# A change to a kernel

A Trainium2 kernel in raw Bass. Each change is traced through the code before it is run; then its result is given, and at the end why.

## The inputs

From the reference program:

~~~python
D_MODEL = 1024
BATCH = 1
SEQ = 512
DEPTH = 1
EPS = 1e-6
MLA_HEADS = 8
MLA_Q_LORA = 256
MLA_KV_LORA = 256
MLA_NOPE = 64
MLA_ROPE = 32
MLA_V = 64
MLA_QK = MLA_NOPE + MLA_ROPE
MLA_W = MLA_HEADS * MLA_V
ROPE_THETA = 10000.0
Q_BLOCK = 128
DN_HEADS = 8
DN_DK = 64
DN_DV = 64
DN_KW = DN_HEADS * DN_DK
DN_VW = DN_HEADS * DN_DV
DN_CONV = 5
DN_CHUNK = 64
MEM_TOKENS = 256
MEM_HEADS = 4
MEM_HD = 128
MEM_W = MEM_HEADS * MEM_HD
N_BRANCH = 3
D_FF = -(-8 * D_MODEL // (3 * 256)) * 256
IN_SIZES = (MLA_Q_LORA, MLA_KV_LORA, MLA_ROPE,
            DN_KW, DN_KW, DN_VW, DN_VW,
            2 * DN_HEADS, 2 * DN_HEADS,
            MEM_W,
            N_BRANCH * D_MODEL)
IN_COLS = sum(IN_SIZES)
kernel_name = "hybrid_mla_gdn_mem_encoder"
_drawn_inputs = setup_inputs
def setup_inputs(seed: int = 0) -> dict:
    key = jax.random.key(seed)
    ks = iter(jax.random.split(key, 40))
    f32 = jnp.float32
    nrm = lambda shape, fan_in: jax.random.normal(next(ks), shape, f32) * (fan_in ** -0.5)
    gain = lambda shape: 1.0 + 0.02 * jax.random.normal(next(ks), shape, f32)
    L = DEPTH
    x = jax.random.normal(next(ks), (BATCH, SEQ, D_MODEL), f32)
    mem = jax.random.normal(next(ks), (BATCH, MEM_TOKENS, D_MODEL), f32)
    positions = (jnp.arange(SEQ, dtype=jnp.int32)[None, :]
                 + jax.random.randint(next(ks), (BATCH, 1), 0, 4096, dtype=jnp.int32))
    a_log = jnp.log(jax.random.uniform(next(ks), (L, 2, DN_HEADS), f32, 1.0, 16.0))
    dt = jnp.exp(jax.random.uniform(next(ks), (L, 2, DN_HEADS), f32,
                                    float(np.log(1e-3)), float(np.log(1e-1))))
    dt_bias = dt + jnp.log(-jnp.expm1(-dt))
    return {
        "x": x,
        "mem": mem,
        "positions": positions,
        "norm_mix": gain((L, D_MODEL)),
        "w_in": nrm((L, D_MODEL, IN_COLS), D_MODEL),
        "mla_q_norm": gain((L, MLA_Q_LORA)),
        "mla_w_uq": nrm((L, MLA_Q_LORA, MLA_HEADS * MLA_QK), MLA_Q_LORA),
        "mla_kv_norm": gain((L, MLA_KV_LORA)),
        "mla_w_ukv": nrm((L, MLA_KV_LORA, MLA_HEADS * (MLA_NOPE + MLA_V)), MLA_KV_LORA),
        "dn_conv": nrm((L, DN_CONV, 2 * DN_KW + DN_VW), DN_CONV),
        "dn_a_log": a_log,
        "dn_dt_bias": dt_bias,
        "dn_out_norm": gain((L, DN_DV)),
        "mem_norm": gain((L, D_MODEL)),
        "mem_w_kv": nrm((L, D_MODEL, 2 * MEM_W), D_MODEL),
        "w_branch_mla": nrm((L, MLA_W, D_MODEL), MLA_W),
        "w_branch_dn": nrm((L, DN_VW, D_MODEL), DN_VW),
        "w_branch_mem": nrm((L, MEM_W, D_MODEL), MEM_W),
        "w_out": nrm((L, D_MODEL, D_MODEL), D_MODEL),
        "norm_ffn": gain((L, D_MODEL)),
        "ffn_w_gate_up": nrm((L, D_MODEL, 2 * D_FF), D_MODEL),
        "ffn_w_down": nrm((L, D_FF, D_MODEL), D_FF),
        "final_norm": gain((D_MODEL,)),
    }
def setup_inputs(seed=0):
    import zlib
    import numpy as np
    out = dict(_drawn_inputs(seed))
    spreads = {}
    factors = {'norm_mix': 4.131,
     'mla_q_norm': 21.451,
     'mla_kv_norm': 23.465,
     'dn_out_norm': 24.93,
     'mem_norm': 29.369,
     'norm_ffn': 13.97,
     'final_norm': 22.575}
    for name, (base, spread) in spreads.items():
        noise = np.random.default_rng([zlib.crc32(name.encode()), seed]).standard_normal(out[name].shape)
        drawn = base * np.exp(spread * noise) if base else spread * noise
        out[name] = __import__('jax').numpy.asarray(drawn.astype(out[name].dtype))
    for name, factor in factors.items():
        out[name] = (out[name] * factor).astype(out[name].dtype)
    return out
~~~

## The kernel

This version passes the check below. Parts that the changes do not touch are left out, as marked.

~~~python
from contextlib import ExitStack
import concourse.bass as bass
from concourse import mybir
import numpy as np
F32 = mybir.dt.float32
F32R = mybir.dt.float32r
BF16 = mybir.dt.bfloat16
I32 = mybir.dt.int32
ALU = mybir.AluOpType
ACT = mybir.ActivationFunctionType
AX = mybir.AxisListType
P = 128
SEQ, D = 512, 1024
NT, KD = SEQ // P, D // P
# ... lines 15 to 17 left out
H, NOPE, ROPE, DV = 8, 64, 32, 64
QK = NOPE + ROPE
LORA = 256
MH, MHD = 4, 128
DK = 64
TAPS = 5
CT = 12
D_FF = 2816
NF = D_FF // P
NP = NF // 2
# ... lines 28 to 48 left out
CW = 288
# ... lines 50 to 70 left out
def weight_blocks(w_in, w_uq, w_ukv, w_mem, w_br, w_out, w_gu):
    def rows(w, c0, n, k0=0, k=KD):
# ... lines 73 to 82 left out
    for i, (k0, k) in enumerate(MV_PARTS):
# ... lines 84 to 99 left out
def psum_uses():
    uses, count, ring = {}, [0] * 8, {}
    def use(key, bank):
        uses[key] = (bank, count[bank])
        count[bank] += 1
    def turn(key, banks):
        n = ring.get(banks, 0)
        ring[banks] = n + 1
        use(key, banks[n % len(banks)])
    low, high, every = (0, 1, 2, 3), (4, 5, 6, 7), tuple(range(8))
# ... lines 110 to 115 left out
    for cb in range(2):
        for t in range(NT):
            turn(("c", cb, t), low)
        for k in range(4):
            turn(("memT", 4 * cb + k), high)
    for k in range(4):
        turn(("cT", k), high)
    for h in range(MH):
        turn(("mq", h), low)
    turn(("gc",), high)
    use(("gtot",), 4)
    for h in range(MH):
        turn(("mk", h), low)
    for m in range(NM):
        use(("mv", m), 6 + m)
    def attention(name, heads, score_banks):
        for n in range(NT * heads):
            turn((name, "S", n), score_banks)
        for n in range(NT * heads):
            turn((name, "PT", n), (4, 5))
        for t in range(NT):
            turn((name, "O", t), (6, 7))
    attention("mem", MH, (0, 1, 2))
    for t in range(NT):
        turn(("mem", "oT", t), (3,))
    def heads(which, t):
        for g in range(2):
            turn((which, t, g), high)
    for t in range(NT):
        turn(("uqA", t), low)
# ... lines 146 to 168 stand in the diff
        turn(("Db", kind, g, p), banks)
    def both(kind, g, banks=high):
        for d in range(2):
            turn((kind, g, d), banks)
    def pairs(kind, g, d, banks):
        for p in range(2):
            turn((kind, g, d, p), banks)
    for n in range(NT * H):
        if n % H == 2 and n > H:
            turn(("mla", "oT", n // H - 1), turning)
        if PREP0 <= n < VALUES0:
            g, i = divmod(n - PREP0, 5)
            if i < 2:
                decay("L", g, i, turning)
            elif i == 2:
                both("kbt", g, turning)
            else:
                pairs("G", g, i - 3, turning)
    for g in range(NT):
        last = g - 1
        for p in range(2):
            turn(("X1", g, p), turning)
# ... lines 191 to 247 left out
def hybrid_encoder_kernel(nc, tables, x, mem, positions, norm_mix, w_in, mla_q_norm, mla_w_uq, mla_kv_norm,
# ... lines 249 to 255 left out
    uses = psum_uses()
# ... lines 257 to 259 left out
    RAW = 3
    ctx = ExitStack()
    with ctx:
        ctx.enter_context(nc.allow_non_contiguous_dma(reason="positions and small vectors, loaded once"))
        base = (nc.sbuf_base + 31) // 32 * 32
        top = [base]
# ... lines 266 to 272 left out
        KB = 1024
        ident = put("ident", [P, P])
# ... lines 275 to 282 left out
        top[0] = max(top[0], shared + 4 * KB)
# ... lines 284 to 291 left out
        cos = put("cos", [P, NT, ROPE // 2])
        sin = put("sin", [P, NT, ROPE // 2])
        lhs_rows = at("lhs_rows", [P, 2, P], F32R, top[0])
        krot = put("krot", [P, 2 * NT, 32])
        warm = put("warm", [P, 8])
        block_in = at("block_in", [P, 256], F32, top[0])
        rope_k = put("rope_k", [P, 4, NT * ROPE // 2])
# ... lines 299 to 310 left out
        w_raw = [at(f"w_raw{i}", [P, 2048], F32, ring + 8 * KB * i) for i in range(RAW)]
        w_hi = [at(f"w_hi{i}", [P, 2048], F32R, ring + 8 * KB * (RAW + i)) for i in range(2)]
        w_lo = [at(f"w_lo{i}", [P, 2048], F32R, ring + 8 * KB * (RAW + 2 + i)) for i in range(2)]
# ... lines 314 to 318 left out
        def v(name, shape, kb, dt=F32):
            return at(name, shape, dt, v0 + int(kb * KB))
# ... lines 321 to 328 left out
        rope_t = v("rope_t", [P, 3, NT * ROPE // 2], 52)
        cT_hi = v("cT_hi", [P, 4, SEQ], 48, F32R)
        cT_lo = v("cT_lo", [P, 4, SEQ], 56, F32R)
        c_tok = v("c_tok", [P, NT, 2 * CW], 32)
        c7_raw = v("c7_raw", [P, 2 * CW], 24)
        c7_hi = v("c7_hi", [P, 2 * CW], 26.25, F32R)
        c7_lo = v("c7_lo", [P, 2 * CW], 28.5, F32R)
        v_mla = v("v_mla", [P, NT, 512], 64)
# ... lines 337 to 346 left out
        qT = v("qT", [QK, H, SEQ], 72)
        kT = v("kT", [QK, H, SEQ], 88)
        qk_tok = v("qk_tok", [P, 2, H * QK], 24)
        rope_x = at("rope_x", [P, 4, 128], F32, v0 + 30 * KB)
        k_tok = v("k_tok", [P, NT, 512], 32)
# ... lines 352 to 357 stand in the diff
        state_g = v("state_g", [P, 2, 4, P], 20)
        scaled = [v("scaled0", [P, 512], 104), v("scaled1", [P, 512], 24)]
# ... lines 360 to 364 left out
        LT = [in_ring(f"LT{i}", [P, 2, 4, P], kb) for i, kb in enumerate((32, 36, 16, 0))]
# ... lines 366 to 369 left out
        Zcomp = in_ring("Zcomp", [P, NT, H, BLOCK], 20)
# ... lines 371 to 376 left out
        block_n = nc.dram_tensor("block_n", (NT, H, P // BLOCK, BLOCK, BLOCK), F32, kind="Internal").ap()
        w_sum = nc.dram_tensor("w_sum", (D_FF, D), F32, kind="Internal").ap()
        block_x = nc.dram_tensor("block_x", (NT, H, P // BLOCK, BLOCK, BLOCK), F32, kind="Internal").ap()
# ... lines 380 to 384 left out
        part = v("part", [P, 2, SEQ], 44)
# ... lines 386 to 399 left out
        psum = ctx.enter_context(nc.psum_tensor("psum", [P, 8, 512], F32))
        def sem(name):
            return ctx.enter_context(nc.semaphore(name))
        bank_full = [sem(f"bank_full{i}") for i in range(8)]
        bank_free = [sem(f"bank_free{i}") for i in range(8)]
        w_landed = [sem(f"w_landed{i}") for i in range(RAW)]
        w_hi_done, w_lo_done, w_part_used = sem("w_hi_done"), sem("w_lo_done"), sem("w_part_used")
# ... lines 407 to 434 left out
        c7_rounded = sem("c7_rounded")
        c7_split = sem("c7_split")
# ... lines 437 to 445 stand in the diff
        dg_g = sem("dg_g")
        gc_ready = sem("gc_ready")
# ... lines 448 to 487 left out
        dw_landed = [sem(f"dw_landed{i}") for i in range(RAW)]
# ... lines 489 to 498 left out
        def bank(key, parts=P, cols=512):
            return psum[0:parts, uses[key][0], 0:cols]
        def claim(pe, key):
            b, n = uses[key]
            if n > 0:
                pe.wait_ge(bank_free[b], n)
        def filled(eng, key):
            b, n = uses[key]
            eng.wait_ge(bank_full[b], n + 1)
        def released(eng, key):
            b, n = uses[key]
            eng.wait_ge(bank_free[b], n + 1)
        def full(key):
            return bank_full[uses[key][0]]
        def free(key):
            return bank_free[uses[key][0]]
        def consumed(eng, n):
# ... lines 516 to 522 stand in the diff
                filled(eng, last)
            else:
                eng.wait_ge(w_part_used, parts_before[n] + 1)
# ... lines 526 to 531 stand in the diff
            return wview(w_lo, index[name])
        def heads(ap, n=DK):
            return ap.unsqueeze(2).broadcast_to([P, ap.shape[1], n])
        def four(ap):
            return ap.unsqueeze(1).broadcast_to([P, 4, ap.shape[1]])
        def f32(ap):
            return ap.bitcast(F32)
        NB = len(blocks)
        def step_in(s):
            return (w_hi[(NB + s) % 2], w_lo[(NB + s) % 2], a_hi[s % 3], a_lo[s % 3])
# ... lines 542 to 551 left out
        def units_of(s):
            return [slice(2, 3), slice(0, 2)] if s == STEPS - 1 else [slice(0, factors(s))]
        tile_of = lambda g, d: g if d == 0 else NT - 1 - g
        HALVES = [(slice(0, 64), slice(64, P)), (slice(64, P), slice(0, 64))]
# ... lines 556 to 562 left out
        def _(sp):
# ... lines 564 to 592 left out
            for n, (name, sources, k, width) in enumerate(blocks):
# ... lines 594 to 605 left out
                if n == 5:
                    last_rows = w_in[0][(KD - 1) * P:KD * P, :]
                    sp.dma_start(c7_raw[:, 0:32], last_rows[:, C_AB:C_AB + 32]).then_inc(c7_landed, 16)
                    sp.dma_start(c7_raw[:, 32:2 * CW], last_rows[:, C_Q:C_Q + 544]).then_inc(c7_landed, 16)
                if n >= RAW:
                    sp.wait_ge(w_lo_done, n - RAW + 1)
                at_col = 0
                dst = w_raw[n % RAW][:, 0:k * width].rearrange("p (k n) -> p k n", k=k)
                if n == 0:
                    sp.dma_start(dst[:, 0:k // 2, :], sources[0][:, 0:k // 2, :]).then_inc(first_landed, 16)
                    sp.dma_start(dst[:, k // 2:k, :], sources[0][:, k // 2:k, :]).then_inc(w_landed[0], 32)
                    continue
                for s in sources:
                    c = s.shape[2]
                    sp.dma_start(dst[:, :, at_col:at_col + c], s).then_inc(w_landed[n % RAW], 32 // len(sources))
                    at_col += c
            upper, lower = (slice(0, D_FF // 2), slice(D_FF // 2, D_FF))
            left, right = slice(0, 512), slice(512, D)
# ... lines 624 to 627 left out
            for s in range(STEPS):
                if s < RAW:
                    sp.wait_ge(w_lo_done, NB - RAW + 1 + s)
                else:
                    sp.wait_ge(dw_lo, s - RAW + 1)
# ... lines 633 to 647 left out
                sp.dma_start(ot[t][:, right], y_out[t][:, right]).then_inc(out_stored, 16)
            sp.wait_ge(out_stored, 16 * (NT + 2))
        @block.gpsimd
# ... lines 651 to 656 stand in the diff
            half = slice(KD // 2 * 256, KD * 256)
            pool.wait_ge(w_hi_done, 1)
            pool.tensor_tensor(w_lo[0][:, half], w_raw[0][:, half], f32(w_hi[0][:, half]), ALU.subtract).then_inc(w_lo_done, 1)
# ... lines 660 to 662 left out
            pool.dma_start(freq[:, :], tables[:, NC:NC + ROPE // 2]).then_inc(consts_landed, 16)
            pool.dma_start(rowsel[:, :], tables[:, NC + ROPE // 2:NC + ROPE // 2 + 10]).then_inc(consts_landed, 16)
# ... lines 665 to 667 left out
            for u in range(2):
                pool.dma_start(onorm[u * DV:(u + 1) * DV, :],
# ... lines 670 to 676 left out
            def rotate(xh, n, cb, sb, scratch, done, count, to=None):
                w = ROPE // 2
                t = [scratch[:, i, 0:n * w].rearrange("p (h w) -> p h w", w=w) for i in range(4)]
                lo_, hi_ = xh[:, :, 0:w], xh[:, :, w:2 * w]
                to = xh if to is None else to
                for dst, half, table in ((t[0], lo_, cb), (t[1], hi_, sb), (t[2], lo_, sb)):
                    link_n[0] += 1
                    pool.tensor_tensor(dst, half, table, ALU.mult).then_inc(pool_done, 1)
                link(pool.tensor_tensor(t[3], hi_, cb, ALU.mult))
                link(pool.tensor_tensor(to[:, :, 0:w], t[0], t[1], ALU.subtract))
                pool.tensor_tensor(to[:, :, w:2 * w], t[2], t[3], ALU.add).then_inc(done, 1)
                pool.wait_ge(done, count)
            pool.wait_ge(c7_rounded, 1)
# ... lines 690 to 696 stand in the diff
                released(pool, ("uqB", t))
                qh = qk_tok[:, t % 2, :].rearrange("p (h n) -> p h n", n=QK)[:, :, NOPE:QK]
                cb, sb = (c[:, t, :].unsqueeze(1).broadcast_to([P, H, ROPE // 2]) for c in (cos, sin))
                rotate(qh, H, cb, sb, rope_x, q_roped, t + 1)
            pool.wait_ge(rstd_dn, 1)
            pool.wait_ge(k_copied_tok, NT)
# ... lines 703 to 709 stand in the diff
                    if g > 0:
                        filled(pool, ("kbt", g - 1, d))
                    pool.tensor_tensor(kb_tok[:, d, :].rearrange("p (h n) -> p h n", n=DK),
                                       k_tok[:, t, :].rearrange("p (h n) -> p h n", n=DK),
                                       heads(neg_beta[:, col(t, d):col(t, d) + 8]), ALU.mult).then_inc(kb_ready, 1)
# ... lines 715 to 733 left out
            def eliminate(k):
                n = BLOCK - 1 - k
                column = blocks[:, :, 0:k, k:k + 1].broadcast_to([P, 2, k, n])
                row = blocks[:, :, k:k + 1, k + 1:BLOCK].broadcast_to([P, 2, k, n])
# ... lines 738 to 759 left out
            def scan_inputs(g):
                for d in range(2):
# ... lines 762 to 765 left out
                    pool.tensor_tensor(rv, v_tok[:, t, :].rearrange("p (h n) -> p h n", n=DV),
                                       heads(dg[:, 3, col(t, d):col(t, d) + 8]), ALU.mult).then_inc(vb_ready, 1)
            def scan_states(g):
                for d in range(2):
                    t = tile_of(g, d)
                    if 0 < g < NT - 1:
                        released(pool, ("KV", g - 1, d))
                        sv, gv = (b[:, d, :, :].rearrange("p j (u n) -> p (j u) n", u=2) for b in (state, state_g))
                        pool.tensor_tensor(gv, sv, heads(egl[:, col(t, d):col(t, d) + 8]), ALU.mult).then_inc(sg_ready, 1)
# ... lines 775 to 828 left out
            def quarter_sum(n):
                part, which = divmod(n, 4)
                size = D_FF // 2 // (SUM_PARTS // 4)
                top = slice(size * part, size * (part + 1))
                low = slice(D_FF // 2 + top.start, D_FF // 2 + top.stop)
# ... lines 834 to 845 left out
            def pair_sums(i):
# ... lines 847 to 849 left out
                pool.tensor_tensor(a(4), a(0), a(3), ALU.subtract).then_inc(act_sums, 1)
                pool.tensor_tensor(a(5), a(1), a(0), ALU.subtract).then_inc(act_sums, 1)
                pool.tensor_tensor(a(6), a(1), a(3), ALU.subtract).then_inc(act_sums, 1)
                pool.wait_ge(act_sums, 5 * i + 3)
                pool.tensor_tensor(a(1), a(2), a(3), ALU.subtract).then_inc(act_sums, 1)
                pool.wait_ge(act_sums, 5 * i + 4)
                pool.tensor_tensor(a(2), a(2), a(0), ALU.subtract).then_inc(act_sums, 1)
# ... lines 857 to 876 left out
        def _(pe):
            def need(name):
                pe.wait_ge(w_lo_done, index[name] + 1)
# ... lines 880 to 883 left out
            def by_feature(key, wname, c0, a_hi, a_lo, n=SEQ, k_n=KD, source=None, m=P):
                claim(pe, key)
                o, c1 = bank(key, m, n), c0 + m
                wh, wl = hi(wname), lo(wname)
                for k in range(k_n):
                    if source:
                        released(pe, (source, k))
                    if wname == ("dn", 0) and c0 == 0 and k == k_n // 2:
                        need(wname)
                    last = product(o, wh[:, k, c0:c1], wl[:, k, c0:c1], a_hi[:, k, 0:n], a_lo[:, k, 0:n],
                                   k == 0, k == k_n - 1)
                last.then_inc(full(key), 1)
            def by_token(key, wname, c0, c1, a_hi, a_lo, t, k_n=KD, k0=0):
                claim(pe, key)
                o = bank(key, P, c1 - c0)
                wh, wl = hi(wname), lo(wname)
                for k in range(k_n):
                    m = product(o, a_hi[:, k0 + k, t * P:(t + 1) * P], a_lo[:, k0 + k, t * P:(t + 1) * P],
                                wh[:, k, c0:c1], wl[:, k, c0:c1], k == 0, k == k_n - 1)
                m.then_inc(full(key), 1)
# ... lines 904 to 910 left out
            pe.transpose(bank(("vec",), P, V_MEM), vrow[0:V_MEM, :], ident[0:V_MEM, 0:V_MEM]).then_inc(full(("vec",)), 1)
# ... lines 912 to 930 left out
            for i in range(6):
# ... lines 932 to 935 left out
                for j in range(2):
                    by_feature(("dn", 2 * i + j), ("dn", i), j * P, hT_hi, hT_lo,
                                   source="hT" if (i, j) == (0, 0) else None)
                    if (i, j) == (0, 0):
                        pe.wait_ge(vec2_landed, 16 * 5)
                        claim(pe, ("vec2",))
                        pe.transpose(bank(("vec2",), P, NV), vrow[:, :], ident[0:NV, 0:NV]).then_inc(full(("vec2",)), 1)
            def latent(cb, t):
                key, tok, cols = ("c", cb, t), slice(t * P, (t + 1) * P), slice(CW * cb, CW * cb + CW)
# ... lines 945 to 990 left out
            def memory_values(n):
                if n == -1:
                    for i, (k0, kn) in enumerate(MV_PARTS):
# ... lines 994 to 996 left out
                        for j in range(NM):
                            key, tok = ("mv", j), slice(j * P, (j + 1) * P)
# ... lines 999 to 1007 left out
            def attention(name, nh, nk, q_of, k_of, v_of, width, beside=lambda n: None):
# ... lines 1009 to 1016 left out
                def turn(n):
                    key = (name, "PT", n)
                    released(pe, (name, "S", n))
                    claim(pe, key)
                    for k in range(nk):
                        m = pe.transpose(bank(key)[:, k * P:(k + 1) * P], p_tok[:, n % 2, k * P:(k + 1) * P], ident[:, :])
                    m.then_inc(full(key), 1)
# ... lines 1024 to 1036 left out
                def rows(t):
# ... lines 1038 to 1040 left out
                    for k in range(4):
                        m = pe.transpose(bank(key)[:, k * P:(k + 1) * P], o_row[:, k * P:(k + 1) * P], ident[:, :])
# ... lines 1043 to 1046 left out
                for n in range(total):
                    turn(n)
# ... lines 1049 to 1052 left out
                    if n % nh == min(2, nh - 1) and n > nh:
                        rows(n // nh - 1)
                    beside(n)
                values(total - 1)
                return rows
# ... lines 1058 to 1061 left out
            for k in range(4):
                released(pe, ("cT", k))
            need(("uq", 0))
# ... lines 1065 to 1073 stand in the diff
                    key = (which, t, g)
                    claim(pe, key)
                    for j in range(4):
                        h = 4 * g + j
                        m = pe.transpose(bank(key, QK)[:, j * P:(j + 1) * P], qk_tok[:, t % 2, h * QK:(h + 1) * QK],
                                         ident[:, :])
                    m.then_inc(full(key), 1)
            def to_tokens(t, pt):
                key = ("tok", t, pt)
                claim(pe, key)
                for j in range(4):
                    m = pe.transpose(bank(key)[:, j * P:(j + 1) * P], dnT[:, 4 * pt + j, t * P:(t + 1) * P], ident[:, :])
                m.then_inc(full(key), 1)
            def turn_rows():
                pe.wait_ge(rowq_ready, 1)
                key = ("rows",)
                claim(pe, key)
                for d in range(2):
                    m = pe.transpose(bank(key)[:, d * P:(d + 1) * P], rowq[:, d, :, :].rearrange("p t r -> p (t r)"), ident[:, :])
                m.then_inc(full(key), 1)
            def turn_keys(k):
                key = ("kT4", k)
                claim(pe, key)
                for t in range(NT):
                    pe.wait_ge(tok_ready, t + 1)
                    m = pe.transpose(bank(key)[:, t * P:(t + 1) * P], k_tok[:, t, k * P:(k + 1) * P], ident[:, :])
                m.then_inc(full(key), 1)
            pe.wait_ge(dnT_ready, CT)
            for t in range(NT):
                up_q(t)
                if t == 0:
# ... lines 1105 to 1128 stand in the diff
                    claim(pe, key)
                    pe.wait_ge(kb_ready, 2 * g + d + 1)
                    for j in range(4):
                        m = pe.transpose(bank(key)[:, j * P:(j + 1) * P], kb_tok[:, d, j * P:(j + 1) * P], ident[:, :])
                    m.then_inc(full(key), 1)
            def decay(kind, g, p):
                for d, key in ((0, ("Df", kind, g, p)), (1, ("Db", kind, g, p))):
                    pe.wait_ge(rows_ready, 2 + d)
                    claim(pe, key)
                    q = slice(32 * tile_of(g, d), 32 * tile_of(g, d) + 32)
                    pe.matmul(bank(key), lhs_rows[q, d, :], rhs_rows[q, d, p, :, :].rearrange("p j n -> p (j n)"), start=True,
                              stop=True).then_inc(full(key), 1)
            def pairs(kind, g, d):
# ... lines 1142 to 1146 left out
                for j in range(4):
                    for p in range(2):
                        key = (kind, g, d, p)
                        half = slice(64 * p, 64 * p + 64)
# ... lines 1151 to 1170 left out
            def latent_scores(n):
# ... lines 1172 to 1174 left out
                pe.matmul(bank(key), qT[:, h, t * P:(t + 1) * P], kT[:, h, :], start=True, stop=True).then_inc(full(key), 1)
# ... lines 1176 to 1182 left out
            def latent_values(n):
# ... lines 1184 to 1194 left out
                m.then_inc(full(key) if h0 == H - 2 else pv_pairs, 1)
# ... lines 1196 to 1492 left out
        def _(act):
# ... lines 1494 to 1498 left out
            def A(o, i, f=ACT.Copy, **kw):
                return nc.scalar.activation(o, i, f, **kw)
            def prep(name):
                if name is None:
                    return
                n = index[name]
                act.wait_ge(w_landed[n % RAW], 32 * (n // RAW + 1))
# ... lines 1506 to 1511 stand in the diff
                return blocks[n][0] if n < len(blocks) and n != FIRST_AFTER_DN else None
            ssq_n = [0]
            def squares(src, scratch, dst, scale=1.0):
# ... lines 1515 to 1517 left out
                A(scratch, src, ACT.Square, scale=scale, accum_out=dst).then_inc(ssq_ready, 1)
# ... lines 1519 to 1525 left out
            def split_T(key, dst, vec, cols=SEQ):
                filled(act, key)
                A(dst, bank(key, P, cols), scale=vcol[:, vec:vec + 1]).then_inc(split_hi, 1)
            act.dma_start(ident[:, :], tables[:, 0:P]).then_inc(vec_landed, 16)
# ... lines 1530 to 1542 left out
            def first_weights(k0, landed, target, done):
                act.wait_ge(landed, target)
                c = slice(k0 * 256, (k0 + KD // 2) * 256)
                A(w_hi[0][:, c], w_raw[0][:, c]).then_inc(done, 1)
# ... lines 1547 to 1575 left out
            for cb in range(2):
                prep(after(("c", cb)))
                for t in range(NT):
                    key = ("c", cb, t)
                    filled(act, key)
                    A(c_tok[:, t, CW * cb:CW * cb + CW], bank(key, P, CW)).then_inc(c_copied, 1)
# ... lines 1582 to 1594 left out
            A(sin[:, :, :].rearrange("p t w -> p (t w)"), rope_t[:, 0, :], ACT.Sin).then_inc(rope_ready, 1)
            A(cos[:, :, :].rearrange("p t w -> p (t w)"), rope_t[:, 1, :], ACT.Sin).then_inc(rope_ready, 1)
# ... lines 1597 to 1654 left out
            act.wait_ge(kr_roped, 1)
            attention("mem", MH, NM, 0, oT_mem, memory_values)
            prep(("ukv", 0))
            out_T("mem", NT - 1, oT_mem)
            def heads_T(which, dst, t, ready):
                for g in range(2):
                    key = (which, t, g)
                    filled(act, key)
                    ins = A(dst[:, 4 * g:4 * g + 4, t * P:(t + 1) * P], bank(key, QK).rearrange("p (h n) -> p h n", h=4))
                    ins.then_inc(free(key), 1)
            for t in range(NT):
                if t >= 2:
                    filled(act, ("qT", t - 2, 1))
                for key, c0, c1 in ((("uqA", t), 0, 512), (("uqB", t), 512, 768)):
                    filled(act, key)
                    ins = A(qk_tok[:, t % 2, c0:c1], bank(key, P, c1 - c0), scale=QK ** -0.5)
                    ins.then_inc(free(key), 1)
                for pt in range(2):
                    key = ("tok", t, pt)
                    filled(act, key)
                    if pt == 1:
                        A(k_tok[:, t, :], bank(key)).then_inc(k_copied_tok, 1)
# ... lines 1677 to 1706 stand in the diff
            def turned_keys(g):
                for d in range(2):
                    key = ("kbt", g, d)
# ... lines 1710 to 1818 left out
            for t in range(NT):
                if t >= 2:
                    act.wait_ge(sq_ready, 2 * NT + t - 1)
                A(square2[:, t % 2, :], o_tok[:, t, :], ACT.Square).then_inc(o_squared, 1)
# ... lines 1823 to 1835 left out
            for c in range(4):
# ... lines 1837 to 1848 left out
                for j in range(2):
                    act.wait_ge(merge_sum, 2 * c + j + 1)
                    A(mT_hi[:, 2 * c + j, :], part[:, j, :]).then_inc(merge_hi, 1)
# ... lines 1852 to 1871 left out
            def step_rounded(s):
                wh, _, _, _ = step_in(s)
# ... lines 1874 to 1880 left out
            def acts_rounded(s):
                if s < STEPS:
                    _, _, ah, _ = step_in(s)
# ... lines 1884 to 1938 left out
        def _(dve):
# ... lines 1940 to 1944 left out
            def tt(o, a, b, op):
                return dve.tensor_tensor(o, a, b, op)
            def prep(name):
                if name is None:
                    return
# ... lines 1950 to 1955 stand in the diff
                n = index[name] + 1
                return blocks[n][0] if n < len(blocks) and n != FIRST_AFTER_DN else None
# ... lines 1958 to 1961 left out
            def rsqrt(which, cols, width, dst, t=0, done=None, begun=False):
                if not begun:
                    mean_squares(cols, width)
                root_of(which, cols, dst, t, done)
            def root_of(which, cols, dst, t=0, done=None):
# ... lines 1967 to 1976 left out
                ins = times(dst, root, tmp)
# ... lines 1978 to 2003 left out
            tt(w_lo[0][:, half], w_raw[0][:, half], f32(w_hi[0][:, half]), ALU.subtract).then_inc(first_lo, 1)
            for k in range(KD):
                split_T(k, ("hT", k), hT_hi[:, k, :], hT_lo[:, k, :], V_MIX + k)
            dve.wait_ge(w_lo_done, 1)
# ... lines 2008 to 2085 left out
            def attention(name, nh, nk, pv_before, beside=lambda n: None):
                cols = nk * P
                width = 512 // nh
                def top(n):
# ... lines 2090 to 2104 left out
                def divide(t):
# ... lines 2106 to 2112 left out
                    ins = tt(o_row[:, :].rearrange("p (h n) -> p h n", n=width),
                             bank(key).rearrange("p (h n) -> p h n", n=width), heads(rinv[:, t % 2, 0:nh], width), ALU.mult)
                    ins.then_inc(free(key), 1)
                top(0)
                for n in range(NT * nh):
                    if n + 1 < NT * nh:
                        top(n + 1)
# ... lines 2120 to 2135 left out
            tt(dg[:, 5, :], dg[:, 1, :], dg[:, 0, :], ALU.subtract).then_inc(gc_ready, 1)
            def query_weights(n):
                if n == -1:
                    prep(("mkv", 4))
# ... lines 2140 to 2151 stand in the diff
            dve.wait_ge(gc_ready, 2)
            filled(dve, ("mem", "oT", NT - 1))
            by_dir = lambda a: a.rearrange("p (t d h) -> p d t h", d=2, h=8)
# ... lines 2155 to 2157 left out
            for d in range(2):
                dve.tensor_copy(rowq[:, d, :, 0:8], gc_top[:, d])
                tt(rowq[:, d, :, 8:16], gc_all[:, d], gc_top[:, d], ALU.subtract)
                dve.tensor_scalar(rowq[:, d, :, 16:24], gc_top[:, d], -1.0, None, ALU.mult)
                link(tt(rowq[:, d, :, 24:32], gc_top[:, d], gc_all[:, d], ALU.subtract))
            dve.wait_ge(nb_ready, 1)
# ... lines 2164 to 2195 stand in the diff
                ins.then_inc(free(key), 1)
                released(dve, key)
            def rows_spread(d):
                ins = tt(rhs_rows[:, d, :, :, :].rearrange("p u j n -> p (u j) n"), row_mid[:, d, :].unsqueeze(1).broadcast_to([P, 8, P]),
                         rowsel[:, 2:10].unsqueeze(2).broadcast_to([P, 8, P]), ALU.mult)
                ins.then_inc(rows_ready, 1)
            def gap(kind, g, p):
# ... lines 2203 to 2205 left out
                dve.scalar_tensor_tensor(out=dec[:, p, :, :], in0=quad(key), scalar=0.0, in1=dec[:, p, :, :], op0=ALU.min,
                                         op1=ALU.subtract).then_inc(free(key), 1)
# ... lines 2208 to 2228 left out
            def latent_top(n):
# ... lines 2230 to 2233 left out
                dve.tensor_reduce(smax[:, n % 4:n % 4 + 1], bank(key), AX.X, ALU.max, negate=True).then_inc(max_ready, 1)
            def latent_turned(n):
                key = ("mla", "PT", n)
                filled(dve, key)
                if n >= 4:
                    t, pair = divmod((n - 4) // 2, H // 2)
                    if pair == H // 2 - 1:
                        filled(dve, ("mla", "O", t))
                    else:
                        dve.wait_ge(pv_pairs, t * (H // 2 - 1) + pair + 1)
# ... lines 2244 to 2247 left out
                released(dve, ("mla", "oT", t))
                tt(oT_mla[:, :, t * P:(t + 1) * P], bank(key).rearrange("p (k n) -> p k n", k=4),
                   o_row[:, :].rearrange("p (k n) -> p k n", k=4), ALU.mult).then_inc(free(key), 1)
# ... lines 2251 to 2256 stand in the diff
                if n + 1 < NT * H:
                    latent_top(n + 1)
                beside_attention(n)
                latent_turned(n)
                if h == H - 1:
# ... lines 2262 to 2314 left out
            def scan_values(g):
                for d in range(2):
# ... lines 2317 to 2320 left out
                    tt(vdec[:, d, :].rearrange("p (h n) -> p h n", n=DV), bank(key).rearrange("p (h n) -> p h n", n=DV),
                       heads(edec[:, c:c + 8]), ALU.mult).then_inc(vdec_ready, 1)
# ... lines 2323 to 2342 left out
            def scan_update(g):
                for d in range(2):
# ... lines 2345 to 2348 left out
                    for p in range(2):
                        h = slice(64 * p, 64 * p + 64)
                        src, dst = quad(key)[h, :, h], state[h, d, :, h]
# ... lines 2352 to 2402 left out
            for t in range(NT):
                dve.wait_ge(o_squared, t + 1)
                dve.tensor_reduce(small[:, 0, t * 8:t * 8 + 8], square2[:, t % 2, :].rearrange("p (h n) -> p h n", n=DV),
                                  AX.X, ALU.add).then_inc(sq_ready, 1)
# ... lines 2407 to 2412 left out
            for t in range(NT):
                ov = o_tok[:, t, :].rearrange("p (h n) -> p h n", n=DV)
                tt(ov, ov, heads(rstd[:, 32 + t * 8:32 + t * 8 + 8]), ALU.mult).then_inc(o_norm, 1)
            prep(("gate", 0, 1))
            for b, src in ((0, oT_mla), (2, oT_mem)):
                dve.wait_ge(osplit_hi, 1 + b // 2)
                tt(oT_lo[:, b, :, :], src[:, :, :], f32(oT_hi[:, b, :, :]), ALU.subtract).then_inc(osplit_lo, 1)
# ... lines 2420 to 2429 left out
            tt(oT_lo[:, 1, :, :], oT_dn[:, :, :], f32(oT_hi[:, 1, :, :]), ALU.subtract).then_inc(osplit_lo, 1)
            for c in range(4):
# ... lines 2432 to 2456 left out
                for j in range(2):
                    dve.wait_ge(merge_hi, 2 * c + j + 1)
                    tt(mT_lo[:, 2 * c + j, :], part[:, j, :], f32(mT_hi[:, 2 * c + j, :]), ALU.subtract).then_inc(merge_lo, 1)
# ... lines 2460 to 2487 left out
            def step_difference(s):
                if s < NP:
                    step_landed(dve, s)
                    d = dw[s % 3]
                    tt(d[:, 0, :], d[:, 0, :], d[:, 3, :], ALU.subtract).then_inc(dw_diff, 1)
            def acts_rest(s):
                _, _, ah, al = step_in(s)
                n, first = factors(s), 3 if s < NP else 0
                dve.wait_ge(a_hi_done, s + 1)
                tt(al[:, 0:n, :], acts[:, s % NP, first:first + n, :], f32(ah[:, 0:n, :]), ALU.subtract).then_inc(a_lo_done, 1)
            def step_rest(s):
                wh, wl, _, _ = step_in(s)
                for n, units in enumerate(units_of(s)):
                    c = slice(512 * units.start, 512 * units.stop)
                    dve.wait_ge(dw_hi, s + 1 + n)
                    tt(wl[:, c], dw[s % 3][:, units, :].rearrange("p a b -> p (a b)"), f32(wh[:, c]),
                       ALU.subtract).then_inc(dw_lo, 1)
            for n, f in enumerate(GU_ORDER):
# ... lines 2506 to 2518 left out
                dst = acts[:, f % NP, 0:4, :].rearrange("p (a u) b -> p u a b", u=2)[:, f // NP]
                tt(dst, in_two(gate_act[:, n % 2, :]), in_two(bank(key)), ALU.mult).then_inc(free(key), 1)
# ... lines 2521 to 2611 left out
~~~

## The check

Each version is built for the chip and then run in the instruction-level simulator with its race detector on. The run must end, and the outputs must be finite and agree with the reference within bounds. A version can fail by a data race, a semaphore race, a deadlock, NaN or inf, wrong values, a read of memory that it has not written, or a refusal by the build. The simulator fills memory that was never written with NaN and refuses most reads of bytes that still belong to an earlier tile.

## Change 1, to the kernel above

~~~diff
--- before.py
+++ after.py
@@ -146,23 +146,24 @@
         turn(("uqB", t), low)
         for part in range(2):
             turn(("tok", t, part), high)
+        if t == 0:
+            turn(("kr",), high)
         if t > 1:
             heads("qT", t - 2)
     for t in range(NT):
-        turn(("kvA", t), low)
-        turn(("kvB", t), low)
-        heads("qT" if t < 2 else "kT", (t + 2) % NT)
-        if t >= 2:
-            for u in (2 * t - 4, 2 * t - 3):
-                turn(("tok", u, 2), high)
-    heads("kT", 2)
-    heads("kT", 3)
+        turn(("kn", t), low)
+        if t < 2:
+            heads("qT", t + 2)
+    turning = (2, 3)
+    turn(("rows",), turning)
+    for t in range(NT):
+        turn(("kvV", t), low)
+    for t in range(NT):
+        turn(("tok", t, 2), high)
     for k in range(2):
         turn(("kT4", k), high)
     for k in (2, 3):
         turn(("kT4", k), (6, 7))
-    turning = (2, 3)
-    turn(("rows",), turning)
     attention("mla", H, (0, 1))
     def decay(kind, g, p, banks):
         turn(("Df", kind, g, p), banks)
@@ -352,6 +353,7 @@
         v_tok = v("v_tok", [P, NT, 512], 56)
         o_tok = v("o_tok", [P, NT, 512], 64)
         square2 = v("square2", [P, 2, 512], 88)
+        square_qk = v("square_qk", [P, 2, 512], 64)
         row_mid = v("row_mid", [P, 2, P], 104)
         rowq = v("rowq", [P, 2, NT, 32], 105)
         state = v("state", [P, 2, 4, P], 16)
@@ -437,9 +439,7 @@
         max_ready = sem("max_ready")
         q_roped = sem("q_roped")
         qT_ready = sem("qT_ready")
-        k_copied = sem("k_copied")
-        k_placed = sem("k_placed")
-        kT_ready = sem("kT_ready")
+        k_even = sem("k_even")
         kr_roped = sem("kr_roped")
         dg_x = sem("dg_x")
         dg_e = sem("dg_e")
@@ -516,7 +516,7 @@
             kind, *i = blocks[n][0]
             last = {"dn": lambda: ("dn", 2 * i[0] + 1), "c": lambda: ("c", i[0], NT - 1), "mq": lambda: ("mq", 2 * i[0] + 1),
                     "mkv": lambda: ("mk", 2 * i[0] + 1) if i[0] < 2 else ("mv", NM - 1) if i[0] == 1 + len(MV_PARTS) else None,
-                    "uq": lambda: ("uqB", NT - 1), "ukv": lambda: ("kvB", NT - 1), "z": lambda: ("z", 2 * i[0] + 1),
+                    "uq": lambda: ("uqB", NT - 1), "ukv": lambda: ("kvV", NT - 1), "z": lambda: ("z", 2 * i[0] + 1),
                     "gate": lambda: ("gate", i[0], i[1], 1), "br": lambda: ("br", i[0], i[1], 1),
                     "wo": lambda: ("wo", i[0], NT - 1) if i[1] == 1 else None, "gu": lambda: ("u", i[0])}[kind]()
             if last:
@@ -526,6 +526,12 @@
         def wview(tiles, n):
             k, width = blocks[n][2], blocks[n][3]
             return tiles[n % len(tiles)][:, 0:k * width].rearrange("p (k n) -> p k n", k=k)
+        def keys_and_values(n):
+            raw = w_raw[n % RAW][:, :].rearrange("p (k h n) -> p k h n", k=2, h=H)
+            split = lambda ap, k, u: ap[:, :].rearrange("p (k u h n) -> p k u h n", k=2, u=2, h=H)[:, k, u]
+            for k in range(2):
+                for u, part in enumerate((slice(0, NOPE), slice(NOPE, 128))):
+                    yield raw[:, k, :, part], split(w_hi[n % 2], k, u), split(w_lo[n % 2], k, u)
         def hi(name):
             return wview(w_hi, index[name])
         def lo(name):
@@ -651,6 +657,7 @@
         def _(pool):
             NC = 4 * P + MASKS * P
             pool.memset(warm[:, 0:1], 1.0).then_inc(warm_ready, 1)
+            pool.memset(krot[:, 0:2, :], 0.0)
             for a, r, n in VEC_ROWS[1:]:
                 pool.dma_start(vrow[r:r + n, :], a.rearrange("(r p) -> r p", p=P)).then_inc(vec2_landed, 16)
             pool.dma_start(vrow[V_CONV:NV, :], dn_conv[0].rearrange("j (r p) -> (j r) p", p=P)).then_inc(vec2_landed, 16)
@@ -690,7 +697,7 @@
             pool.tensor_tensor(c7_lo[:, :], c7_raw[:, :], f32(c7_hi[:, :]), ALU.subtract).then_inc(c7_split, 1)
             pool.wait_ge(rope_ready, 2)
             pool.wait_ge(c_copied, 2 * NT)
-            rotate(c_tok[:, :, 2 * CW - ROPE:2 * CW], NT, cos[:, :, :], sin[:, :, :], rope_k, kr_roped, 1, krot[:, 0:NT, :])
+            rotate(c_tok[:, :, 2 * CW - ROPE:2 * CW], NT, cos[:, :, :], sin[:, :, :], rope_k, kr_roped, 1, krot[:, 2:2 + NT, :])
             released(pool, ("mem", "oT", NT - 1))
             for t in range(NT):
                 released(pool, ("uqA", t))
@@ -703,7 +710,7 @@
             for t in range(NT):
                 kv_ = k_tok[:, t, :].rearrange("p (h n) -> p h n", n=DK)
                 pool.tensor_tensor(kv_, kv_, heads(rstd[:, 32 + t * 8:32 + t * 8 + 8]), ALU.mult).then_inc(tok_ready, 1)
-            filled(pool, ("kvB", NT - 1))
+            filled(pool, ("kvV", NT - 1))
             def scale_keys(g):
                 for d in range(2):
                     t = tile_of(g, d)
@@ -1065,9 +1072,17 @@
             def up_q(t):
                 by_token(("uqA", t), ("uq", 0), 0, 512, cT_hi, cT_lo, t, k_n=2)
                 by_token(("uqB", t), ("uq", 0), 512, 768, cT_hi, cT_lo, t, k_n=2)
-            def up_kv(t):
-                by_token(("kvA", t), ("ukv", 0), 0, 512, cT_hi, cT_lo, t, k_n=2, k0=2)
-                by_token(("kvB", t), ("ukv", 0), 512, 1024, cT_hi, cT_lo, t, k_n=2, k0=2)
+            def up_keys(u):
+                by_feature(("kn", u), ("ukv", 0), u * P, cT_hi[:, 2:4], cT_lo[:, 2:4], k_n=2)
+            def up_values(t):
+                by_token(("kvV", t), ("ukv", 0), 512, 1024, cT_hi, cT_lo, t, k_n=2, k0=2)
+            def turn_rotary():
+                key = ("kr",)
+                pe.wait_ge(kr_roped, 1)
+                claim(pe, key)
+                for t in range(NT):
+                    m = pe.transpose(bank(key, QK)[:, t * P:(t + 1) * P], krot[:, t:t + 3, :].rearrange("p a b -> p (a b)"), ident[:, :])
+                m.then_inc(full(key), 1)
             def head_T(which, t, ready):
                 pe.wait_ge(ready, t + 1)
                 for g in range(2):
@@ -1105,24 +1120,26 @@
                     turn_out(NT - 1)
                 for pt in range(2):
                     to_tokens(t, pt)
+                if t == 0:
+                    turn_rotary()
                 if t > 1:
                     head_T("qT", t - 2, q_roped)
             need(("ukv", 0))
+            for u in range(NT):
+                up_keys(u)
+                if u < 2:
+                    head_T("qT", u + 2, q_roped)
+            turn_rows()
             for t in range(NT):
-                up_kv(t)
-                if t < 2:
-                    head_T("qT", t + 2, q_roped)
-                else:
-                    head_T("kT", t - 2, k_placed)
-                    for u in (2 * t - 4, 2 * t - 3):
-                        to_tokens(u, 2)
-            head_T("kT", 2, k_placed)
-            turn_rows()
-            head_T("kT", 3, k_placed)
+                up_values(t)
+            for t in range(NT):
+                to_tokens(t, 2)
             for k in range(2):
                 turn_keys(k)
             released(pe, ("qT", NT - 1, 1))
-            released(pe, ("kT", NT - 1, 1))
+            for t in range(NT):
+                released(pe, ("kn", t))
+                released(pe, ("kvV", t))
             def scaled_keys(g):
                 for d in range(2):
                     key = ("kbt", g, d)
@@ -1506,6 +1523,11 @@
                 if n >= 2:
                     consumed(act, n - 2)
                 size = blocks[n][2] * blocks[n][3]
+                if name == ("ukv", 0):
+                    for raw, top, _ in keys_and_values(n):
+                        ins = A(top, raw)
+                    ins.then_inc(w_hi_done, 1)
+                    return
                 A(w_hi[n % 2][:, 0:size], w_raw[n % RAW][:, 0:size]).then_inc(w_hi_done, 1)
             def after(name):
                 n = index[name] + 1
@@ -1677,30 +1699,27 @@
                     n = 2 * t + pt
                     if n >= 2:
                         act.wait_ge(sq_ready, n - 1)
-                    A(square2[:, n % 2, :], bank(key), ACT.Square).then_inc(free(key), 1)
+                    A(square_qk[:, n % 2, :], bank(key), ACT.Square).then_inc(free(key), 1)
                 if t > 1:
                     heads_T("qT", qT, t - 2, qT_ready)
             root("qk", small[:, 2, :], small[:, 1, :])
             act.wait_ge(sq_ready, 2 * NT)
+            for u in range(NT):
+                key = ("kn", u)
+                filled(act, key)
+                A(kT[0:NOPE, 2 * u, :], bank(key, NOPE)).then_inc(k_even, 1)
+                if u < 2:
+                    heads_T("qT", qT, u + 2, qT_ready)
             for t in range(NT):
-                for i, nm in enumerate(("kvA", "kvB")):
-                    key = (nm, t)
-                    filled(act, key)
-                    kvh = bank(key).rearrange("p (h n) -> p h n", n=128)
-                    A(v_mla[:, t, 256 * i:256 * i + 256].rearrange("p (h n) -> p h n", n=DV),
-                      kvh[:, :, NOPE:128]).then_inc(k_copied, 1)
-                if t < 2:
-                    heads_T("qT", qT, t + 2, qT_ready)
-                else:
-                    heads_T("kT", kT, t - 2, kT_ready)
-            heads_T("kT", kT, 2, kT_ready)
+                key = ("kvV", t)
+                filled(act, key)
+                A(v_mla[:, t, :], bank(key)).then_inc(free(key), 1)
             def exp_tables():
                 A(warm[:, 7:8], warm[:, 0:1], ACT.Exp)
             def turned_normed(k):
                 key = ("kT4", k)
                 filled(act, key)
                 A(dnT[:, 4 + k, :], bank(key)).then_inc(free(key), 1)
-            heads_T("kT", kT, 3, kT_ready)
             for k in range(2):
                 turned_normed(k)
             exp_tables()
@@ -1950,6 +1969,11 @@
                 n = index[name]
                 size = blocks[n][2] * blocks[n][3]
                 dve.wait_ge(w_hi_done, n + 1)
+                if name == ("ukv", 0):
+                    for raw, top, rest in keys_and_values(n):
+                        ins = tt(rest, raw, f32(top), ALU.subtract)
+                    ins.then_inc(w_lo_done, 1)
+                    return
                 tt(w_lo[n % 2][:, 0:size], w_raw[n % RAW][:, 0:size], f32(w_hi[n % 2][:, 0:size]),
                    ALU.subtract).then_inc(w_lo_done, 1)
             def after(name):
@@ -2140,12 +2164,21 @@
                     prep(("uq", 0))
             attention("mem", MH, NM, 0, query_weights)
             prep(("ukv", 0))
+            def rotary_rows(hs, last=False):
+                key = ("kr",)
+                filled(dve, key)
+                for h in hs:
+                    ins = dve.tensor_copy(kT[NOPE:QK, h, :], psum[NOPE:QK, uses[key][0], :])
+                if last:
+                    ins.then_inc(free(key), 1)
             for t in range(NT):
+                if t < 2:
+                    rotary_rows(range(4 * t, 4 * t + 4), last=t == 1)
                 for pt in range(2):
                     n = 2 * t + pt
                     released(dve, ("tok", t, pt))
                     dve.tensor_reduce(small[:, 0, pt * 32 + t * 8:pt * 32 + t * 8 + 8],
-                                      square2[:, n % 2, :].rearrange("p (h n) -> p h n", n=DK), AX.X,
+                                      square_qk[:, n % 2, :].rearrange("p (h n) -> p h n", n=DK), AX.X,
                                       ALU.add).then_inc(sq_ready, 1)
             dve.wait_ge(sq_ready, 2 * NT)
             mean_squares(slice(0, 64), 1.0)
@@ -2164,32 +2197,17 @@
             tt(neg_bexp[:, :], neg_beta[:, :], dg[:, 4, :], ALU.mult).then_inc(rowq_ready, 1)
             rsqrt("qk", slice(0, 64), 1.0, rstd[:, :], begun=True)
             dve.tensor_scalar(rstd[:, 0:32], rstd[:, 0:32], DK ** -0.5, None, ALU.mult).then_inc(rstd_dn, 1)
-            dve.wait_ge(kr_roped, 1)
-            for t in range(NT):
-                if t < 2:
-                    filled(dve, ("qT", t + 2, 1))
-                else:
-                    filled(dve, ("kT", t - 2, 1))
-                dst = qk_tok[:, t % 2, :].rearrange("p (h n) -> p h n", n=QK)
-                for i, nm in enumerate(("kvA", "kvB")):
-                    key = (nm, t)
-                    dve.wait_ge(k_copied, 2 * t + i + 1)
-                    dve.tensor_copy(dst[:, 4 * i:4 * i + 4, 0:NOPE],
-                                    bank(key).rearrange("p (h n) -> p h n", n=128)[:, :, 0:NOPE]).then_inc(free(key), 1)
-                kr = krot[:, t:t + 1, :].broadcast_to([P, H, ROPE])
-                dve.tensor_copy(dst[:, :, NOPE:QK], kr).then_inc(k_placed, 1)
-                for u in (2 * t - 4, 2 * t - 3) if t >= 2 else ():
-                    key = ("tok", u, 2)
-                    filled(dve, key)
-                    if u == 0:
-                        filled(dve, ("kvB", NT - 1))
-                    dve.tensor_copy(v_tok[:, u, :], bank(key)).then_inc(free(key), 1)
+            for u in range(NT):
+                key = ("kn", u)
+                filled(dve, key)
+                dve.wait_ge(k_even, u + 1)
+                dve.tensor_copy(kT[0:NOPE, 2 * u + 1, :], psum[NOPE:P, uses[key][0], :]).then_inc(free(key), 1)
             def quad(key):
                 return bank(key).rearrange("p (h n) -> p h n", h=4)
             def rows_split():
                 key = ("rows",)
                 filled(dve, key)
-                dve.wait_ge(k_placed, NT)
+                released(dve, ("kr",))
                 two = bank(key, P, 2 * P).rearrange("p (d n) -> p d n", d=2)
                 dve.tensor_scalar(lhs_rows[:, :, :], two, rowsel[:, 0:1], rowsel[:, 1:2], ALU.mult, ALU.add).then_inc(rows_ready, 1)
                 ins = dve.tensor_scalar(row_mid[:, :, :], two, rowsel[:, 1:2], rowsel[:, 0:1], ALU.mult, ALU.add)
@@ -2251,6 +2269,12 @@
             rows_split()
             for d in range(2):
                 rows_spread(d)
+            for t in range(NT):
+                key = ("tok", t, 2)
+                filled(dve, key)
+                if t == 0:
+                    filled(dve, ("kvV", NT - 1))
+                dve.tensor_copy(v_tok[:, t, :], bank(key)).then_inc(free(key), 1)
             latent_top(0)
             for n in range(NT * H):
                 t, h = divmod(n, H)
~~~

### Trace

1. Hunks in order.
   - PSUM table: `("kr",)` is added to `high`. `kn` and `kvV` replace `kvA`/`kvB` in `low`. `rows` moves between them, and the `("tok", t, 2)` uses come last.
   - `square_qk` is placed at 64 KB.
   - Semaphore `k_even` replaces three others.
   - `consumed` names `kvV`.
   - `keys_and_values` permutes the `ukv` columns.
   - Pool: memset of `krot[:, 0:2]`, and the rotary result goes to slots 2 to 5.
   - Pool: the guard before `scale_keys` names `kvV`.
   - PE: `up_keys`, `up_values`, `turn_rotary`, a new order and new `released` waits.
   - ACT: permuted prep, `kT` even heads, `v_mla` copies.
   - DVE: permuted prep, rotary rows, odd heads, a new guard in `rows_split`, and the `v_tok` copies after `rows_spread`.

2. Column permutation. Does each feature land in the right head? The raw block is 2 × 1024 = 2048 columns. `"p (k h n)"` with k=2, h=8 gives n=128. The parts 0:64 and 64:128 go to `"p (k u h n)"` with n=64. Key head h therefore occupies columns 64h to 64h+63, and values occupy 512 + 64h onward. `up_keys(u)` takes columns 128u to 128u+127, which are heads 2u and 2u+1. `up_values` takes 512:1024 in head order, matching the whole-row write `v_mla[:, t, :]`. All four source parts are split, so all 2048 destination columns are written.

3. Counts for that block. ACT issues four copies and the last increments `w_hi_done` once. DVE waits `n + 1`, issues four subtractions and increments `w_lo_done` once. The Trainium skill's PSUM page calls the ScalarE and VectorE queues strict FIFO, so the last increment follows its predecessors. The input waits and `consumed(act, n - 2)` precede the new branch. Each DVE subtraction reads only the `top` parts covered by that increment.

4. `by_feature` operands. `cT_hi[:, 2:4]` has two slices, and k runs 0 and 1. The output is `[128, 512]` fp32, one bank. The slices are the KV latents that `k0=2` selected before. The `("dn", 0)` branch does not fire.

5. Rotary rows. Input `krot[:, t:t+3, :]` is 96 columns, and slot t+2 becomes output rows 64 to 95. Slot t+2 holds token tile t, since the rotation writes `krot[:, 2:2 + NT, :]`. At t=0, slots 0 and 1 are the memset zeros. At t=1 the slots are 1, 2, 3, and at t=3 they are 3, 4, 5. Every read byte has a writer.

6. Is the memset ordered with PE, having no increment? `kr_roped` comes from a later Pool instruction. The Trainium skill's GPSIMD page says each core starts N+1 only after its share of N, and that completion needs all eight cores. The later increment therefore covers the memset, and the rotation writes disjoint slots.

7. `lhs_rows` is laid at `top[0]` just before `krot` is put. Both are 1024 bytes per partition, so they overlap. `rows_split` overwrites that memory after `released(dve, ("kr",))`. That bank is freed by the last of eight DVE copies, which follow `filled(dve, ("kr",))`. The transposes have finished reading by then, and this closes the alias.

8. `square_qk` occupies 64 to 68 KB, inside `v_mla` (64 to 72 KB). ACT writes `v_mla` only after `act.wait_ge(sq_ready, 2 * NT)`, when all eight reductions have read it. `kT` spans 88 to 104 KB, so early rotary writes would have hit the old `square2` at 88; the move avoids that. The memory attention's buffers are left out, but PE issues its remaining work before `turn_rotary`, and the DVE copies wait for that later fill.

9. Partition moves. `kT[NOPE:QK]` from PSUM 64:96 keeps its lanes. `kT[0:NOPE, 2u+1]` from PSUM 64:128 moves 64 partitions from start 64 to start 0. Each operand takes its own start partition from dim 0, and one count covers both. There is one PSUM input, and both sides are fp32. ACT reads rows 0:64 of the same bank, which are other quadrants than DVE's rows 64:128, and DVE also waits `k_even >= u + 1` first, so no bank collision occurs. ACT does not touch the `kn` bank again before DVE frees it.

10. High banks, relative index: tok00=0, tok01=1, kr=2, tok10=3, tok11=4, tok20=5, tok21=6, qT0=7,8, tok30=9, tok31=10, qT1=11,12, qT2=13,14, qT3=15,16, tok(t,2)=17..20, kT4=21,22. Index 6 reuses kr's bank. DVE frees it at t=1 after reductions of tok00 and tok01, which ACT already produced. ACT at t=2 waits for `("qT", 0, 1)`, index 8, needing index 4 freed by ACT at t=1. Index 13 needs index 9, freed at ACT t=3. Indices 17 to 20 need the `qT` copies. Index 21 needs tok(0,2), freed by DVE. PE order equals table order throughout, and the releases above come before the waits that need them, so no cycle appears here.

11. Low banks. `kn` uses four banks once each, `rows` takes one of (2, 3), then `kvV` takes all four. PE issues the same order. `turn_rows` needs a `kn` release: ACT copies `kn` after `root("qk", ...)`, and DVE copies after `rstd_dn`; neither needs a later PE product. The `kvV` sharing the `rows` bank needs its release in `rows_split`, which waits only for `rows` and `kr`. DVE reaches it before any wait on `kvV`. That order is essential and holds.

12. `v_tok` (56 to 64 KB) overlaps `cT_lo`. The first copy waits `filled(dve, ("kvV", NT - 1))`, after all reads of `cT_lo` in PE order. `kb_tok` keeps its Pool guard on the same fill.

13. `rows_spread` now runs before the last `kvV`, while `cT_hi` and `ukv` weights may still be read. Does `rhs_rows` overlap them? Its placement is left out, so no fault can be shown. `row_mid` at 104 KB is clear of both. This is a residual risk.

14. Attention entry. PE waits for `("qT", 3, 1)`, all `kn` and all `kvV`. A `kn` release covers the even heads through `k_even`, the odd heads directly, and the earlier rotary copies by DVE order. `kvV` releases cover `v_mla`. The removed `kT` wait is replaced fully. DVE takes tok(t,2) before `latent_top(0)`, while PE issues them before attention, so entry does not cycle.

15. Weighing. No printed line yields a fault. The riskiest shown access is the `krot`/`lhs_rows` overlap, closed by `released(dve, ("kr",))`. The unseen placement of `rhs_rows` and the shifted later high-bank assignments leave some doubt about a race or deadlock. The forecast is a pass.

Verdict before the run: it passes the check (chance of passing: 79 in 100).

### Result

The version passed the check. It also gave the right result on a Trainium2 chip.

## Why change 1 passed

A near version deadlocked:

~~~text
DeadlockException: Deadlock detected!
simulate(): machine quiescent with 21 timeline(s) still parked — deadlock:
  core 0 I-219: parked on SemWait { wait: SyncWait { sync_type: semaphore, id: 171, ant_name: Some("lt_ready"), wait_mode: sem_ge_imm, wait_value: Some(2), wait_reg: None }, receive_overhead_ns: 0 }
  core 0 I-2227: parked on SemWait { wait: SyncWait { sync_type: semaphore, id: 112, ant_name: Some("bank_free4"), wait_mode: sem_ge_imm, wait_value: Some(15), wait_reg: None }, receive_overhead_ns: 29 }
[cut]
~~~

From that version to this one:

~~~diff
--- before.py
+++ after.py
@@ -354,4 +354,5 @@
         o_tok = v("o_tok", [P, NT, 512], 64)
         square2 = v("square2", [P, 2, 512], 88)
+        square_qk = v("square_qk", [P, 2, 512], 64)
         row_mid = v("row_mid", [P, 2, P], 104)
         rowq = v("rowq", [P, 2, NT, 32], 105)
@@ -1699,5 +1700,5 @@
                     if n >= 2:
                         act.wait_ge(sq_ready, n - 1)
-                    A(square2[:, n % 2, :], bank(key), ACT.Square).then_inc(free(key), 1)
+                    A(square_qk[:, n % 2, :], bank(key), ACT.Square).then_inc(free(key), 1)
                 if t > 1:
                     heads_T("qT", qT, t - 2, qT_ready)
@@ -2172,11 +2173,11 @@
                     ins.then_inc(free(key), 1)
             for t in range(NT):
-                if t in (2, 3):
-                    rotary_rows(range(3 * t - 4, 3 * t - 1))
+                if t < 2:
+                    rotary_rows(range(4 * t, 4 * t + 4), last=t == 1)
                 for pt in range(2):
                     n = 2 * t + pt
                     released(dve, ("tok", t, pt))
                     dve.tensor_reduce(small[:, 0, pt * 32 + t * 8:pt * 32 + t * 8 + 8],
-                                      square2[:, n % 2, :].rearrange("p (h n) -> p h n", n=DK), AX.X,
+                                      square_qk[:, n % 2, :].rearrange("p (h n) -> p h n", n=DK), AX.X,
                                       ALU.add).then_inc(sq_ready, 1)
             dve.wait_ge(sq_ready, 2 * NT)
@@ -2197,5 +2198,4 @@
             rsqrt("qk", slice(0, 64), 1.0, rstd[:, :], begun=True)
             dve.tensor_scalar(rstd[:, 0:32], rstd[:, 0:32], DK ** -0.5, None, ALU.mult).then_inc(rstd_dn, 1)
-            rotary_rows((0, 1), last=True)
             for u in range(NT):
                 key = ("kn", u)
~~~

The tightest place is the PSUM slot of `("kr",)`. In the `high` ring it is followed by the tok uses (1,0), (1,1), (2,0) and (2,1), so `("tok", 2, 1)` reuses its bank. PE's `claim` therefore needs the increment from `rotary_rows`.

Here `rotary_rows(range(4 * t, 4 * t + 4), last=t == 1)` frees the bank before DVE first waits on tile 1, and so before it waits on `("tok", 2, 1)`.

The near version freed it only in `rotary_rows((0, 1), last=True)`, after `dve.wait_ge(sq_ready, 2 * NT)`. DVE would first have to pass `released(dve, ("tok", 2, 1))`. That needs ACT's square, hence PE's fill, hence the release that DVE has not reached. This is a cycle on every schedule. The message names no key and no engine, but its `bank_free4` wait for 15 matches PE's claim of `("tok", 2, 1)` in this cycle, since DVE's `released` on that key would wait for 16; the `lt_ready` wait is likely downstream.

The late copy had a reason: heads 0 and 1 of `kT` occupy 88 to 92 KB, exactly the old `square2`. `square_qk` at 64 KB removes that overlap, and ACT's `act.wait_ge(sq_ready, 2 * NT)` holds back `v_mla`, which shares those bytes.

The deciding rule comes from the code: a claim must not need a release placed behind a wait on that claim's own product. The near version on a chip: not run.

The trace in hindsight. The forecast was right. Step 10 decided it: relative index 6, `("tok", 2, 1)`, reuses index 2, `("kr",)`, and DVE frees it at t=1. Step 8 adds why the copies can be that early: `square_qk` at 64 to 68 KB is clear of `kT` at 88 to 104 KB. Recounted, both hold, as do the eight copies and the 1024-byte alias of step 7. Step 13 rested on the left-out placement of `rhs_rows`, and step 8 left the memory attention's buffers open. The simulator run reports no race for either on its schedule, and the chip run gave the right result. Step 15's doubt about the high banks is settled by the pass for this order.

To carry over. When a change adds a use to a PSUM ring, find the later use that inherits its bank and check that the releasing engine reaches the release before any wait that depends on that later use. If a buffer overlap forced the release late, check the new placement's own overlaps too.
